# A change to a kernel

A Trainium2 kernel in raw Bass. Each change is traced through the code before it is run; then its result is given, and at the end why.

## The inputs

From the reference program:

~~~python
D_MODEL = 2048
BATCH = 1
SEQ = 512
DEPTH = 2
DEC_BATCH = 8
DEC_SEQ = 4
PAST_LEN = 4096
PAGE_SIZE = 128
PLE_DIM = 256
CONV_W = 4
EPS = 1e-6
N_EVEN = (DEPTH + 1) // 2
N_ODD = DEPTH // 2
DN_HEADS = 8
DN_DK = 128
DN_DV = 128
DN_W = DN_HEADS * DN_DV
DN_QKV = 2 * DN_HEADS * DN_DK + DN_W
DN_CHUNK = 64
GLA_HEADS = 4
GLA_DK = 128
GLA_DV = 256
GLA_KW = GLA_HEADS * GLA_DK
GLA_W = GLA_HEADS * GLA_DV
GLA_RANK = 16
GLA_GATE_NORM = 16.0
GLA_CHUNK = 16
AB_SIZES = (DN_QKV, DN_HEADS, DN_HEADS, DN_W, GLA_KW, GLA_KW, GLA_W, GLA_RANK, GLA_W)
AB_IN = sum(AB_SIZES)
AB_OUT = DN_W + GLA_W
SSD_HEADS = 16
SSD_HEADDIM = 64
SSD_W = SSD_HEADS * SSD_HEADDIM
SSD_GROUPS = 4
SSD_STATE = 64
SSD_XBC = SSD_W + 2 * SSD_GROUPS * SSD_STATE
SSD_CHUNK = 64
LRU_W = 1024
LRU_BLOCKS = 16
LRU_BS = LRU_W // LRU_BLOCKS
LRU_C = 8.0
CD_SIZES = (SSD_W, SSD_XBC, SSD_HEADS, LRU_W, LRU_W)
CD_IN = sum(CD_SIZES)
CD_OUT = SSD_W + LRU_W
kernel_name = 'hybrid_deltanet_gla_ssd_rglru_step'
~~~

The reference program's inputs, by name, type and shape:

~~~text
x_prompt: float32 [1, 512, 2048]
x_sample: float32 [8, 4, 2048]
state_dn: float32 [1, 8, 8, 128, 128]
state_dn_conv: float32 [1, 8, 3, 3072]
state_gla: float32 [1, 8, 4, 128, 256]
state_ssd: float32 [1, 8, 16, 64, 64]
state_ssd_conv: float32 [1, 8, 3, 1536]
state_lru: float32 [1, 8, 1024]
state_lru_conv: float32 [1, 8, 3, 1024]
p_prompt: float32 [2, 1, 512, 256]
p_sample: float32 [2, 8, 4, 256]
norm_g: float32 [2, 2048]
final_norm: float32 [2048]
ab_w_in: float32 [1, 2048, 7200]
dn_conv_w: float32 [1, 4, 3072]
dn_a_log: float32 [1, 8]
dn_dt_bias: float32 [1, 8]
dn_norm: float32 [1, 128]
gla_wa2: float32 [1, 16, 512]
gla_ba: float32 [1, 512]
gla_norm: float32 [1, 256]
ab_w_out: float32 [1, 2048, 2048]
cd_w_in: float32 [1, 2048, 4624]
ssd_conv_w: float32 [1, 4, 1536]
ssd_conv_b: float32 [1, 1536]
ssd_a_log: float32 [1, 16]
ssd_dt_bias: float32 [1, 16]
ssd_d: float32 [1, 16]
ssd_norm: float32 [1, 1024]
lru_conv_w: float32 [1, 4, 1024]
lru_conv_b: float32 [1, 1024]
lru_wa: float32 [1, 16, 64, 64]
lru_ba: float32 [1, 1024]
lru_wx: float32 [1, 16, 64, 64]
lru_bx: float32 [1, 1024]
lru_lambda: float32 [1, 1024]
cd_w_out: float32 [1, 2048, 2048]
ple_w_proj: float32 [2, 256, 2048]
ple_norm: float32 [2, 2048]
ple_w_gate: float32 [2, 2048, 2048]
~~~

## The kernel

This version passes the check below. Parts that the changes do not touch are left out, as marked.

~~~python
from contextlib import ExitStack
import concourse.bass as bass
from concourse import mybir
F32, F32R, BF16, U16 = mybir.dt.float32, mybir.dt.float32r, mybir.dt.bfloat16, mybir.dt.uint16
ALU = mybir.AluOpType
ACT = mybir.ActivationFunctionType
P = 128
D_MODEL, SEQ, NB, LS = 2048, 512, 8, 4
NS = NB * LS
T = SEQ + NS
NT = SEQ // P
KT = D_MODEL // P
# ... lines 13 to 15 left out
GLA_H, GLA_KW, GLA_W, GLA_R = 4, 512, 1024, 16
SSD_H, SSD_W, SSD_G, SSD_N = 16, 1024, 4, 64
SSD_XBC = SSD_W + 2 * SSD_G * SSD_N
LRU_W = 1024
TAPS = 4
HALF = T // 2
D0 = SEQ - HALF
# ... lines 23 to 72 left out
LEAD = {"dn": lambda h: 36 - 2 * max(0, h - 1), "gla": lambda h: (34, 28, 24, 20)[h], "bc": lambda _: 4,
        "ssd": lambda p: 30 - 2 * p, "lru": lambda j: (16, 14, 13, 12, 11, 10, 10, 10)[j]}
EARLY, LAST_GROUP = (14, 14), 22
PER_UNIT = {"dn_ln": 3, "dn_kb": 2, "dn_x": 6, "dn_tt": 6, "dn_u": 5, "dn_s": 4, "gl_at": 8, "gl_v": 2, "gl_o1": 2,
            "gl_snew": 2, "gl_um": 1, "gl_ed": 7, "gl_E": 7, "gl_qkt": 7, "gl_osq": 2, "sp_D": 2, "bc_b": 2,
            "bc_cb": 4, "tail_copied": 1, "nrm_ln": 1}
UNITS = [("ab_rows", 0)] + [("dn", h) for h in range(DN_H)] + [("gla", h) for h in range(GLA_H)] + [("ab_tail", 0)]
UNITS_CD = [("cd_rows", 0), ("bc", 0)] + [("ssd", p) for p in range(SSD_H // 2)] + \
           [("lru", j) for j in range(LRU_W // P)] + [("cd_tail", 0)]
def group_table():
    order, count = [], {}
    def add(unit, name, reader, value):
        order.append((unit, name, reader, value))
    def once(unit, name, reader):
        count[reader] = count.get(reader, 0) + 1
        add(unit, name, reader, count[reader])
    for t in range(NT + 1):
        if t == NT:
            once(("setup", 0), "pv", "in_copied")
        for i in range(2):
            once(("setup", 0), f"x{t}{i}", "in_copied")
    once(("norm", 0), "n", "nrm_ln")
    once(("setup", 0), "h0", "in_copied")
    once(("setup", 0), "h1", "in_copied")
    for unit in UNITS:
        kind, h = unit
        if kind == "ab_rows":
            once(unit, "c0", "rows_copied")
        if kind == "dn":
            for n, r, i in dn_groups():
                add(unit, n, r, PER_UNIT.get(r, 1) * h + i)
        if kind == "gla":
            for n, r, i in gla_groups(h):
                add(unit, n, r, PER_UNIT.get(r, 1) * h + i)
        if kind == "ab_tail":
            for i in range(3):
                once(unit, f"t{i}", "tail_copied")
    for layer in range(2):
        if layer:
            for unit in UNITS_CD:
                kind, h = unit
                if kind == "cd_rows":
                    once(unit, "eg", "rows_copied")
                    once(unit, "c0", "rows_copied")
                if kind == "bc":
                    add(unit, "bt", "bc_b", 1)
                    add(unit, "bts", "bc_b", 2)
                    for g in range(4):
                        add(unit, f"cb{g}", "bc_cb", g + 1)
                if kind == "ssd":
                    for n, r, i in ssd_groups(h):
                        add(unit, n, r, h // 2 + 1 if r == "sp_ln" else PER_UNIT.get(r, 1) * h + i)
                if kind == "lru":
                    add(unit, "r", "lr_r", h + 1)
                    add(unit, "i", "lr_i", h + 1)
                if kind == "cd_tail":
                    for i in range(3):
                        once(unit, f"t{i}", "tail_copied")
        once(("norm", 1 + 2 * layer), "n", "nrm_ln")
        for i in range(2):
            add(("gate", layer), f"p{i}", "p_lo", (KT + 2) * layer + i + 1)
        for c in range(KT):
            if layer and c:
                once(("gate", layer), f"y{c - 1}", "out_copied")
            once(("gate", layer), f"g{c}", "gate_read")
        once(("norm", 2 + 2 * layer), "n", "nrm_ln")
        if layer:
# ... lines 140 to 146 stand in the diff
dn_nwk y_smp dn_u dn_um dn_s dn_gs dn_snew dn_osq dn_o1 dn_rstd dn_y
gl_q gl_abs gl_m gl_l gl_G gl_eg gl_kd gl_kf gl_qg gl_ed gl_E gl_qkt gl_at gl_kend gl_v gl_s gl_um gl_gs gl_snew gl_osq
gl_o1 gl_ln gl_rstd gl_y
bc_conv bc_silu bc_b bc_cb
sp_conv sp_silu sp_D sp_ebc sp_A sp_v sp_um sp_s sp_gs sp_snew sp_i sp_o sp_y sp_sq pair_sum sp_ln sp_rstd sp_out
lr_conv lr_r lr_i lr_a lr_t lr_sq lr_hs lr_y
tail_copied tail_made sp_sel ssd_stored y_stored0 y_stored1 p_loaded p_hi p_lo wp_loaded0 wp_loaded1 gate_sig gate_read gate_done out_copied tok_rstd out_dve out_act out_smp""".split()
PARAM_ROWS = {
    "norm_g": (0, 0, 32), "final_norm": (0, 32, 16), "ple_norm": (0, 48, 32), "ssd_norm": (0, 80, 8),
    "dn_conv_w": (1, 0, 96), "gla_ba": (1, 96, 4), "dn_norm": (1, 100, 1), "gla_norm": (1, 101, 2),
    "ssd_conv_w": (2, 0, 48), "ssd_conv_b": (2, 48, 12), "lru_conv_w": (2, 60, 32), "lru_conv_b": (2, 92, 8),
    "lru_ba": (2, 100, 8), "lru_bx": (2, 108, 8), "lru_lambda": (2, 116, 8)}
PARAM_DMAS = len(PARAM_ROWS) + 7
ROW_DMAS = 7
def as_rows(ap):
    if len(ap.shape) == 1:
        return ap.rearrange("(c x) -> c x", x=P)
    if len(ap.shape) == 2:
        return ap.rearrange("l (c x) -> (l c) x", x=P)
    return ap.rearrange("l t (c x) -> (l t c) x", x=P)
def trunk(nc, I, O):
    with ExitStack() as ctx:
        def sb(name, shape, dt=F32):
            return ctx.enter_context(nc.sbuf_tensor(name, shape, dt))
        S = {n: ctx.enter_context(nc.semaphore("s_" + n)) for n in SEMS}
        psd = [ctx.enter_context(nc.psum_tensor(f"psd{i}", [P, 1024], F32)) for i in range(2)]
        psw = [ctx.enter_context(nc.psum_tensor(f"psw{i}", [P, 1024], F32)) for i in range(2)]
        xh, xl = sb("xh", [P, KT, T], F32R), sb("xl", [P, KT, T], F32R)
        arena = sb("arena", [P, KT * T])
        KH = KT // 2
        QH, NW = KT // 4, 6
        NQ = KT // QH
        w_raw = sb("w_raw", [P, NW, QH, P])
        w_hi, w_lo = sb("w_hi", [P, NW, QH, P], F32R), sb("w_lo", [P, NW, QH, P], F32R)
        with nc.sbuf_tensor("raws", [P, 6 * T], F32) as raws:
            pass
        rawsR = sb("rawsR", [P, 6 * T], F32R)
        with nc.sbuf_tensor("mix", [P, 5 * T], F32) as mix:
            pass
        mixR = sb("mixR", [P, 5 * T], F32R)
        stage = mix[:, 3 * T:5 * T].rearrange("p (e t) -> p e t", e=2)
        extra = sb("extra", [P, 4 * T])
        sbuf = sb("states", [P, 2048])
        hist = sb("hist", [P, 44, 36])
        smp = sb("smp", [P, 4, NB, TAPS - 1 + LS])
        pv = sb("pv", [P, 3 * P])
        cols = sb("cols", [P, NT + 1, P])
        rowG, rowB, rowlr = (mix[:, T * i:T * i + T] for i in range(3))
        ident, ones = sb("ident", [P, P]), sb("ones", [P, P])
        cb16 = sb("cb16", [P, 14 * P + P + P + 32 + T + 8 * 32 + 8], BF16)
        c32 = sb("c32", [P, 6 * 32 + 2 + 4], BF16)
        masks = sb("masks", [P, CUT + NS], BF16)
        sel = sb("sel", [P, 2, 4, 32])
        cst = sb("cst", [P, 8])
        egt = sb("egt", [P, SSD_H * 12 + 8])
        small = sb("small", [P, 64])
        selp = sb("selp", [P, P], F32R)
        rowR, onehot = sb("rowR", [P, T], F32R), sb("onehot", [P, 2, SSD_H], F32R)
        rstd = sb("rstd", [P, T])
        wa2 = sb("wa2", [P, GLA_KW])
        C32 = c32[:, 0:6 * 32].rearrange("p (l j) -> p l j", l=6)
        mine2, mine4 = c32[:, 6 * 32:6 * 32 + 2], c32[0:64, 6 * 32 + 2:6 * 32 + 6]
# ... lines 209 to 218 left out
        hD = nc.dram_tensor("hT_scratch", [KT, P, T], F32, kind="Internal").ap()
        def pvc(name, i, n=1):
            col, row, _ = PARAM_ROWS[name]
# ... lines 222 to 247 left out
        def hT(c):
            return arena[:, T * c:T * (c + 1)]
# ... lines 250 to 258 left out
        GROUPS = group_table()
        NO = {(u, n): i for i, (u, n, _, _) in enumerate(GROUPS)}
# ... lines 261 to 280 left out
        staged = {}
        for units in (UNITS, UNITS_CD):
            tiles = [d for u in units for part in "xvz" for d in RAW.get((u, part), []) if d not in DIRECT]
            for i, d in enumerate(tiles):
                staged[d] = i
        count = [0, 0]
        for d in sorted(staged):
            e = sum(count) % 2
            count[e] += 1
            staged[d] = (staged[d], e, 16 * count[e])
# ... lines 291 to 294 left out
        for d, t in enumerate(TILES):
# ... lines 296 to 299 left out
            elif d - 1 not in (first["out0"], first["out1"]):
# ... lines 301 to 317 left out
        LAST = (("gla", GLA_H - 1), ("lru", LRU_W // P - 1))
        target, early = {}, {}
        for ph, units, into in (("ab", UNITS, "out0"), ("cd", UNITS_CD, "out1")):
            last = SL * (ROWS[ph] + 1)
            for i, u in enumerate(units):
# ... lines 323 to 326 left out
                mine = [n for (v, n, _, _) in GROUPS if v == u]
# ... lines 328 to 337 left out
        mine = [n for (v, n, _, _) in GROUPS if v == LAST[0]]
        for j, n in enumerate(mine):
            here, ahead = (target[LAST[0], m] - first_slice("out0") for m in (n, mine[min(j + 1, len(mine) - 1)]))
            early[LAST[0], n] = (0, max(0, min(KT - 2, ahead + 3, here + SL - 1)))
# ... lines 342 to 357 left out
        for u in UNITS + UNITS_CD:
# ... lines 359 to 362 left out
            if u in (LAST[0], ("lru", LRU_W // P - 2), LAST[1]):
# ... lines 364 to 382 left out
        for u in UNITS + UNITS_CD:
            if u[0] in ("dn", "bc", "ssd", "lru"):
                smp_of[u] = max(smp_of.values(), default=0) + (2 if u[0] == "bc" else 1)
# ... lines 386 to 391 left out
        def y_sample(c):
            flat, i = (hist, c) if c < OUT_AT else (stage, c - OUT_AT)
# ... lines 394 to 406 left out
        def _(sp):
            def load_x(t):
                _, n = tok(t)
# ... lines 410 to 414 left out
            for q in range(NQ * len(TILES)):
                name, layer, starts, *_ = TILES[q // NQ]
# ... lines 417 to 429 left out
            for i, (flat, c0, c1) in enumerate(((hist, 0, P * OUT_AT), (stage, P * OUT_AT, D_MODEL))):
# ... lines 431 to 434 left out
        landed, count = [], [0] * NW
        for q in range(NQ * len(TILES)):
            count[q % NW] += 16 * len(TILES[q // NQ][2])
            landed.append(count[q % NW])
        @block.tensor
        def _(pe):
            at = [0]
            def dense_slice(n):
# ... lines 443 to 449 left out
                if head:
                    pe.wait_ge(S["x_hi"], KT * ph + k + 1)
                if k % QH == 0:
                    pe.wait_ge(S["lo_ready"], q + 1)
                out = psd[d % 2]
                for i, (w, x) in enumerate(((w_hi, xh), (w_lo, xh), (w_hi, xl))):
                    if head and i == 2:
                        pe.wait_ge(S["x_ready"], KT * ph + k + 1)
                    for half in range(2):
                        mm = pe.matmul(out[:, D0 + HALF * half:D0 + HALF * (half + 1)], w[:, r, k % QH, :],
# ... lines 460 to 466 left out
            def group(u, name):
# ... lines 468 to 470 left out
                if g >= 2:
                    _, _, reader, value = GROUPS[g - 2]
# ... lines 473 to 535 left out
            def norm(i):
                W = group(("norm", i), "n")
                pe.wait_ge(S["sq_added"], i + 1)
# ... lines 539 to 761 left out
            def ssd(p):
# ... lines 763 to 808 left out
                if p % 2:
                    W = group(u, "n")
                    pe.wait_ge(S["pair_sum"], GLA_H + p // 2 + 1)
                    all_tokens(W, ones[:, :], stage[:, 0, :], start=True, stop=True).then_inc(S["work_ready"], 1)
# ... lines 813 to 829 left out
            def y_transposes(c):
                W = group(("gate", 1), f"y{c}")
                pe.wait_ge(S["y_done"], c + 1)
                to_token_major(W, extra[:, T * (c % 2):T * (c % 2) + T]).then_inc(S["work_ready"], 1)
            def token_norm():
                W = group(("norm", 4), "n")
                pe.wait_ge(S["sq_summed"], 4 * (KT - 2))
                last = T * (2 + (KT - 1) % 2)
                for i, sums in enumerate((sbuf[:, T:2 * T], extra[:, last:last + T])):
                    if i:
                        pe.wait_ge(S["nrm_sq"], 4 * KT)
# ... lines 841 to 845 left out
            def gate(layer):
# ... lines 847 to 856 left out
                for c in range(KT):
# ... lines 858 to 862 left out
                    if c == 0:
                        _, _, reader, value = GROUPS[NO[u, "p1"]]
# ... lines 865 to 873 left out
            pe.wait_ge(S["dve_chain"], 1)
            for t in range(NT + 1):
                _, n = tok(t)
# ... lines 877 to 907 left out
            for u in UNITS:
                if u[0] == "ab_rows":
                    columns_of_rows(u)
                elif u[0] == "dn":
                    dn(u[1])
                elif u[0] == "gla":
# ... lines 914 to 922 left out
            for u in UNITS_CD:
# ... lines 924 to 929 left out
                elif u[0] == "bc":
                    bc()
                elif u[0] == "ssd":
                    ssd(u[1])
                elif u[0] == "lru":
# ... lines 935 to 944 left out
        def _(act):
            at, chained, stores, split, loaded = [0], [0], [0], [0, 0], [0, 0]
            def link(ins):
                chained[0] += 1
                ins.then_inc(S["act_chain"], 1)
                act.wait_ge(S["act_chain"], chained[0])
# ... lines 951 to 955 left out
            def store_tile(d):
                stores[0] = d + 1
                if d in staged:
                    i, e, n = staged[d]
                    act.wait_ge(S[f"dense_read{d % 2}"], d // 2 + 1)
                    act.dma_start(uT[i], stage[:, e, :]).then_inc(S[f"stage_stored{e}"], 16)
# ... lines 962 to 987 left out
            def square(i, c, before=None):
# ... lines 989 to 991 left out
                elif i:
# ... lines 993 to 995 left out
                if c >= 3:
                    act.wait_ge(S["sq_summed"], (KT - 2) * (i - 1) + c - 2)
                dst = sbuf[:, T:2 * T] if c == 0 else extra[:, T * (2 + c % 2):T * (3 + c % 2)]
                act.activation(dst, hT(c), ACT.Square).then_inc(S["nrm_sq"], 1)
            def norm(i):
                W = group(("norm", i), "n")
                rstd_of(W, rstd[:, :], 1.0 / D_MODEL, i + 1, S["nrm_rstd"], S["nrm_ln"])
            def hi_part(ph, c, y=None):
# ... lines 1004 to 1006 left out
                if src is None:
                    act.copy(xh[:, c, :], y).then_inc(S["x_hi"], 1)
                else:
                    act.mul(xh[:, c, :], hT(c), src[:, c:c + 1]).then_inc(S["x_hi"], 1)
# ... lines 1011 to 1019 left out
            def rows_ab():
# ... lines 1021 to 1023 left out
                act.wait_ge(S["h_stored"], 48)
# ... lines 1025 to 1052 left out
            def dn(h):
# ... lines 1054 to 1075 left out
                for n, _, _ in dn_groups()[5:21]:
# ... lines 1077 to 1093 left out
                act.wait_ge(S["z_loaded"], zloads[u])
                act.activation(z, z, ACT.Silu).then_inc(S["dn_z"], 1)
# ... lines 1096 to 1115 left out
            def gla(h):
# ... lines 1117 to 1142 left out
                if u == LAST[0]:
                    skip(u, "o0")
                act.wait_ge(S["z_loaded"], zloads[u])
                act.activation(raws[:, 4 * T:6 * T], raws[:, 4 * T:6 * T], ACT.Silu).then_inc(S["gl_z"], 1)
# ... lines 1147 to 1174 left out
            def ssd(p):
# ... lines 1176 to 1189 left out
                act.activation(raw_tile(u, "z"), raw_tile(u, "z"), ACT.Silu).then_inc(S["cd_z"], 1)
# ... lines 1191 to 1201 left out
                act.activation(stage[:, e, :], extra[:, 1024 + T * e:1024 + T * (e + 1)], ACT.Square).then_inc(S["sp_sq"], 1)
# ... lines 1203 to 1205 left out
            def lru(j):
# ... lines 1207 to 1218 left out
                if u != LAST[1]:
# ... lines 1220 to 1224 left out
                def gate_of(n):
                    fill(SL * (RAW[("lru", n), "z"][0] + 1) + 2)
                    act.wait_ge(*evicted(("lru", n), "z"))
                    act.activation(raw_tile(("lru", n), "z"), raw_tile(("lru", n), "z"), ACT.Silu).then_inc(S["cd_z"], 1)
                if u == LAST[1]:
# ... lines 1230 to 1235 left out
                elif not x_before_z(j):
# ... lines 1237 to 1246 left out
            def y_load(layer, k):
                nb = Y_BUFS[layer]
                if k == 0:
                    act.wait_ge(S["out_stored"], stored[LAST[0]] if layer == 0 else stored["lru", 6])
                if k == 3 and layer == 0:
                    act.wait_ge(S["gl_qkt"], 7 * GLA_H)
                if k >= nb:
                    act.wait_ge(S["x_ready"], KT * (1 + 3 * layer) + k - nb + 1)
# ... lines 1255 to 1258 left out
            def y_parts(layer, to):
                while split[layer] < to:
# ... lines 1261 to 1266 left out
                    elif layer == 0:
# ... lines 1268 to 1321 left out
            def y_copy(c):
                W = group(("gate", 1), f"y{c}")
                act.wait_ge(S["nrm_sq"], 3 * KT + c + 1)
                act.copy(hT(c)[:, 0:SEQ], W[:, 0:SEQ])
                act.copy(y_sample(c), W[0:NS, SEQ:SEQ + P]).then_inc(S["out_copied"], 1)
            def token_scales():
# ... lines 1328 to 1330 left out
                act.activation(token_rstd(NT, NS), W[0:NS, NT:NT + 1], ACT.Ln, bias=cst[0:NS, 0:1], scale=1.0 / D_MODEL)\
                   .then_inc(S["nrm_ln"], 1)
                act.wait_ge(S["nrm_ln"], 5)
# ... lines 1334 to 1342 left out
            act.wait_ge(S["dve_chain"], 1)
            act.wait_ge(S["pool_chain"], 1)
            u = ("setup", 0)
            for t in range(NT + 1):
                c0, n = tok(t)
                if t == NT:
# ... lines 1349 to 1351 left out
                    act.copy(pv[:, 2 * P:2 * P + 124], W[:, 2 * P:2 * P + 124]).then_inc(S["in_copied"], 1)
                for i in range(2):
                    W = group(u, f"x{t}{i}")
                    dst = arena[:, :].rearrange("p (c t) -> p c t", c=KT)[:, 8 * i:8 * i + 8, c0:c0 + n]
                    act.copy(dst, W[:, :].rearrange("p (c t) -> p c t", c=8)[:, :, 0:n]).then_inc(S["in_copied"], 1)
            split_hi(0)
            act.wait_ge(S["in_copied"], X_COPIED)
# ... lines 1359 to 1372 left out
            act.copy(hist[:, 0:24, 0:24], W[:, 0:768].rearrange("p (i r) -> p i r", i=24)[:, :, 0:24]).then_inc(S["in_copied"], 1)
            W = group(u, "h1")
            act.copy(hist[:, 24:36, 0:24], W[:, 0:288].rearrange("p (i r) -> p i r", i=12))
            act.copy(hist[:, 36:44, 0:32], W[:, 512:768].rearrange("p (i r) -> p i r", i=8)).then_inc(S["in_copied"], 1)
            for u in UNITS:
# ... lines 1378 to 1380 left out
                elif u[0] == "dn":
                    dn(u[1])
                elif u[0] == "gla":
# ... lines 1384 to 1395 left out
            for u in UNITS_CD:
                if u[0] == "cd_rows":
                    d = ROWS["cd"]
                    fill(SL * (d + 1) + 2)
                    act.wait_ge(S["h_stored"], 128)
# ... lines 1401 to 1409 left out
                elif u[0] == "bc":
                    bc()
                elif u[0] == "ssd":
                    ssd(u[1])
                elif u[0] == "lru":
# ... lines 1415 to 1425 left out
        def _(dve):
            at, chained, evac, split, used = [0], [0], [0], [0, 0], set()
            def go(ins):
                chained[0] += 1
                ins.then_inc(S["dve_chain"], 1)
            def wait_chain():
                dve.wait_ge(S["dve_chain"], chained[0])
# ... lines 1433 to 1439 left out
            def evacuate(d):
# ... lines 1441 to 1445 left out
                if d in DIRECT:
                    dst = raws[:, T * DIRECT[d]:T * DIRECT[d] + T]
                    u, part = TILES[d][4], TILES[d][5]
                    if u in CD:
                        m = CD.index(u)
                        assert m < 2 or (CD[m - 2], part) in used
                        if part == "x":
                            dve.wait_ge(S["x_read"], max(1, m))
                if d in staged:
                    _, e, n = staged[d]
                    dst = stage[:, e, :]
                    if n > 16:
                        dve.wait_ge(S[f"stage_stored{e}"], n - 16)
                if d in (first["ab"], first["cd"]):
                    dve.wait_ge(S["nrm_rstd"], 1 if d == first["ab"] else 3)
                dve.tensor_tensor(dst, psd[d % 2][:, D0:D0 + T], rstd[:, :], ALU.mult)\
# ... lines 1462 to 1484 left out
            def lo_part(ph, c, y=None):
                dve.wait_ge(S["x_hi"], KT * ph + c + 1)
                src = norm_scale(ph)
                if src is None:
                    dve.tensor_tensor(xl[:, c, :], y, xh[:, c, :].bitcast(F32), ALU.subtract).then_inc(S["x_ready"], 1)
                else:
                    dve.scalar_tensor_tensor(xl[:, c, :], hT(c), src[:, c:c + 1], xh[:, c, :].bitcast(F32), ALU.mult,
                                             ALU.subtract).then_inc(S["x_ready"], 1)
# ... lines 1493 to 1500 left out
            def token_scales():
                W = group(("gate", 1), f"y{KT - 1}")
                dve.wait_ge(S["nrm_sq"], 4 * KT)
                dve.tensor_copy(hT(KT - 1)[:, 0:SEQ], W[:, 0:SEQ])
# ... lines 1505 to 1512 left out
                for flat, n in ((hist, P * OUT_AT), (stage, P * (KT - OUT_AT))):
                    ys = flat[0:NS].rearrange("p a b -> p (a b)")[:, 0:n]
                    dve.tensor_scalar(ys, ys, token_rstd(NT, NS), None, ALU.mult).then_inc(S["out_smp"], 1)
            def conv_tap(tiles, tap, samples, wcol, bcol, dst, done, src=0):
                if tap:
                    wait_chain()
                for i in tiles:
# ... lines 1520 to 1528 left out
                    elif samples and tap == TAPS - 1 and i == tiles[-1]:
# ... lines 1530 to 1600 left out
            def rows_ab():
                base = SL * (ROWS["ab"] + 1) + 2
                fill(base)
                dve.wait_ge(S["h_stored"], 48)
# ... lines 1605 to 1623 left out
            def rows_cd():
                base = SL * (ROWS["cd"] + 1) + 2
                fill(base)
                dve.wait_ge(S["h_stored"], 128)
# ... lines 1628 to 1646 left out
            def dn(h):
# ... lines 1648 to 1693 left out
                if h == 0:
                    dve.wait_ge(S["h_stored"], 64)
# ... lines 1696 to 1761 left out
                dve.wait_ge(S["dn_z"], h + 1)
# ... lines 1763 to 1768 left out
            def gla(h):
# ... lines 1770 to 1845 left out
                for e in range(2):
                    W = group(u, f"o{e}")
                    dve.wait_ge(S["gl_osq"], 2 * h + e + 1)
                    dve.wait_ge(S["gl_z"], h + 1)
# ... lines 1850 to 1886 left out
            def ssd(p):
# ... lines 1888 to 1952 left out
                dve.wait_ge(S["cd_z"], p + 1)
                dve.tensor_tensor(y, t1, raw_tile(u, "z"), ALU.mult).then_inc(S["sp_y"], 1)
                used.add((u, "z"))
                if e2:
                    dve.wait_ge(S["sp_sq"], p + 1)
                    dve.tensor_tensor(stage[:, 0, :], stage[:, 0, :], stage[:, 1, :], ALU.add).then_inc(S["pair_sum"], 1)
# ... lines 1959 to 1969 left out
            def lru(j):
                u = ("lru", j)
                def conv_x(n):
                    used.add((("lru", n), "x"))
                    fill(SL * (RAW[("lru", n), "x"][0] + 1) + 2)
                    dve.wait_ge(*evicted(("lru", n)))
                    conv((0,), lambda i, w: pvc("lru_conv_w", 8 * w + n), lambda i: pvc("lru_conv_b", n),
                         lambda i: lru_slot(n, 0), smp_of["lru", n], S["lr_conv"], src=2 * (n % 2))
                if j == 0:
                    fill(target[u, "start"])
                    conv_x(0)
                x_first = x_before_z(j)
                skip(u, "r")
                skip(u, "i")
                if x_first:
                    conv_x(j + 1)
                if j:
                    free(("lru", j - 1))
                xc, y, ig, a, th, b, hs = (lru_slot(j, i) for i in range(7))
                dve.wait_ge(S["lr_a"], j + 1)
                go(dve.tensor_tensor(ig, ig, xc, ALU.mult))
                link(dve.tensor_tensor(b, a, a, ALU.mult))
                link(dve.scalar_tensor_tensor(b, b, 1.0, th, ALU.add, ALU.mult))
                dve.tensor_scalar(b, b, 1e-30, None, ALU.max).then_inc(S["lr_t"], 1)
                starts = a[:, SEQ:T].rearrange("p (b i) -> p b i", b=NB)[:, :, 0]
                bs = b[:, SEQ:T].rearrange("p (b i) -> p b i", b=NB)[:, :, 0]
                link(dve.tensor_tensor(small[:, 32:40], starts, hist[:, 36 + j, 24:32], ALU.mult))
                go(dve.memset(a[:, 0:1], 0.0))
                go(dve.memset(starts, 0.0))
                if u != LAST[1]:
                    fill(lru_middle(j))
                    if not x_first:
                        conv_x(j + 1)
                else:
                    y_parts(1, 4)
                dve.wait_ge(S["lr_sq"], j + 1)
                link(dve.tensor_tensor(b, b, ig, ALU.mult))
                link(dve.tensor_tensor(bs, bs, small[:, 32:40], ALU.add))
                dve.tensor_tensor_scan(hs, a, b, 0.0, ALU.mult, ALU.add).then_inc(S["lr_hs"], 1)
                def gated(n):
                    dve.wait_ge(S["lr_hs"], n + 1)
                    fill(SL * (RAW[("lru", n), "z"][0] + 1) + 2)
                    dve.wait_ge(S["cd_z"], SSD_H // 2 + n + 1)
                    dve.tensor_tensor(lru_slot(n, 1), lru_slot(n, 6), raw_tile(("lru", n), "z"), ALU.mult).then_inc(S["lr_y"], 1)
                    used.add((("lru", n), "z"))
                if u == LAST[1]:
                    gated(j - 1)
                    y_parts(1, 6)
                    fill(first_slice("out1") + 2)
                    y_parts(1, 11)
                    gated(j)
                    y_parts(1, KT - 2)
                elif not x_first:
                    gated(j)
            def y_parts(layer, to):
                while split[layer] < to:
                    k = split[layer]
                    lo_part(1 + 3 * layer, k, y_source(layer, k))
                    split[layer] += 1
            def out_proj(layer):
                for c in range(KT):
                    d = first[f"out{layer}"] + c
                    if c < KT - 1:
                        fill(SL * (d + 1))
# ... lines 2034 to 2042 stand in the diff
            def proj_lo(layer, c):
                dve.wait_ge(S["p_hi"], (KT + 2) * layer + c + 3)
                dve.tensor_tensor(wp_lo[:, c % 2], wp[:, c % 2], wp_hi[:, c % 2].bitcast(F32), ALU.subtract)\
                   .then_inc(S["p_lo"], 1)
            def gate(layer):
                u = ("gate", layer)
                for c in range(KT):
                    d = first[f"gate{layer}"] + c
                    if c < KT - 1 or layer:
                        fill(SL * (d + 1))
                    else:
                        last_tile(3)
                    dve.wait_ge(S["slice_done"], SL * (d + 1))
                    if c == 0:
                        dve.wait_ge(S["nrm_rstd"], 2 * layer + 2)
                    else:
                        dve.wait_ge(S["gate_done"], KT * layer + c)
                    e = extra[:, T * (c % 2):T * (c % 2) + T]
                    if layer and c >= 2:
                        dve.wait_ge(S["work_ready"], NO[u, f"y{c - 2}"] + 1)
                    dve.tensor_tensor(e, psd[d % 2][:, D0:D0 + T], rstd[:, :], ALU.mult)\
                       .then_inc(S[f"dense_read{d % 2}"], 1)
                    if c == 0:
                        group(u, "p1")
                        for i in range(2):
                            dve.wait_ge(S["p_hi"], (KT + 2) * layer + i + 1)
                            dve.tensor_tensor(p_lo[:, i, :], psw[NO[u, f"p{i}"] % 2][:, 0:T], p_hi[:, i, :].bitcast(F32),
                                              ALU.subtract).then_inc(S["p_lo"], 1)
                        proj_lo(layer, 0)
                    W = group(u, f"g{c}")
                    dve.wait_ge(S["gate_sig"], KT * layer + c + 1)
                    dve.tensor_tensor(e, e, W[:, WT], ALU.mult).then_inc(S["gate_read"], 1)
                    dve.wait_ge(S["gate_read"], KT * layer + c + 1)
                    dve.tensor_tensor(hT(c), hT(c), e, ALU.add).then_inc(S["gate_done"], 1)
                    if c + 1 < KT:
                        proj_lo(layer, c + 1)
                    if layer:
                        dve.wait_ge(S["gate_done"], KT + c + 1)
                        dve.tensor_scalar(e, hT(c), pvc("final_norm", c), None, ALU.mult).then_inc(S["y_done"], 1)
                if layer == 0:
                    dve.wait_ge(S["gate_done"], KT)
                    lo_part(3, KT - 1)
            dve.memset(ones[:, :], 1.0)
            dve.memset(cst[:, 0:1], EPS)
            go(dve.memset(cst[:, 1:2], 1.0))
            go(dve.memset(rowR[:, :].bitcast(F32), 0.0))
            go(dve.memset(onehot[:, :, :].bitcast(F32), 0.0))
            wait_chain()
            dve.wait_ge(S["consts_loaded"], 16)
            for base in range(0, P, 32):
                go(dve.tensor_copy(onehot[base:base + SSD_H, base // 64, :], ident[base:base + SSD_H, base:base + SSD_H]))
            dve.wait_ge(S["pool_chain"], 1)
            def square_sum(t, i):
                _, n = tok(t)
                x = [src[0:n, 4 * P * (i - c0 // 4):4 * P * (i - c0 // 4) + 4 * P] for src, c0, c1 in x_parts(t)
                     if c0 <= 4 * i < c1][0]
                at_s = 4 * t + i
                link(dve.tensor_tensor_reduce(rstd[0:n, 0:4 * P], x, x, 1.0, 0.0, ALU.mult, ALU.add,
                                              small[0:n, at_s:at_s + 1]))
            for t in range(NT):
                dve.wait_ge(S[f"xy_loaded{t}"], 16 * len(x_parts(t)))
                for i in range(4):
# ... lines 2105 to 2107 left out
            for c in range(KT):
# ... lines 2109 to 2115 left out
                if c == 12:
# ... lines 2117 to 2121 left out
                    dve.tensor_scalar(small[:, 41:42], cst[:, 1:2], 1.0, None, ALU.mult).then_inc(S["sq_added"], 1)
# ... lines 2123 to 2145 left out
            for u in UNITS:
# ... lines 2147 to 2149 left out
                elif u[0] == "dn":
                    dn(u[1])
                elif u[0] == "gla":
# ... lines 2153 to 2157 left out
            for u in UNITS_CD:
# ... lines 2159 to 2162 left out
                elif u[0] == "bc":
                    bc()
                elif u[0] == "ssd":
                    ssd(u[1])
                elif u[0] == "lru":
# ... lines 2168 to 2174 left out
        def _(pool):
            chained, reads = [0], [0]
            def link(ins):
                chained[0] += 1
                ins.then_inc(S["pool_chain"], 1)
                pool.wait_ge(S["pool_chain"], chained[0])
            def load_raws(u, part="x"):
                tiles = RAW[u, part]
                n, at = len(tiles), sum(len(RAW.get((u, p), [])) for p in "xvz"["xvz".index(part)::-1][1:])
                for e in range(2):
                    last = [staged[d][2] for d in tiles if staged[d][1] == e]
                    if last:
                        pool.wait_ge(S[f"stage_stored{e}"], last[-1])
                i = staged[tiles[0]][0]
# ... lines 2189 to 2202 left out
                        ins.then_inc(S["smp_ready"], 1)
                    else:
                        link(ins)
                for i in range(n):
                    x = raws[:, T * (src + i):T * (src + i) + T]
                    if tile(i) < 36:
                        tails(x, tile(i), 1 if u[0] in ("bc", "ssd") and i == n - 1 else 0)
            def tails(x, tile, last):
                link(pool.tensor_copy(hist[:, tile, 0:3], x[:, SEQ - 3:SEQ]))
                ins = pool.tensor_copy(hist[:, tile, 3:27].rearrange("p (b r) -> p b r", b=NB),
                                       x[:, SEQ:T].rearrange("p (b s) -> p b s", b=NB)[:, :, 1:])
                if last:
                    reads[0] += 1
                    ins.then_inc(S["x_read"], 1)
                    pool.wait_ge(S["x_read"], reads[0])
                else:
                    link(ins)
            pool.memset(selp[:, :].bitcast(F32), 0.0)
            pool.memset(small[:, :], 0.0)
            link(pool.memset(hist[:, :, :], 0.0))
            for name, (col, row, n) in PARAM_ROWS.items():
                pool.dma_start(cols[row:row + n, col, :], as_rows(I[name])).then_inc(S["params_loaded"], 16)
            pool.wait_ge(S["in_copied"], X_COPIED)
            arena3 = arena[:, :].rearrange("p (c t) -> p c t", c=KT)
            def store_h(q):
                pool.dma_start(hD[4 * q:4 * q + 4].rearrange("c p t -> p c t"), arena3[:, 4 * q:4 * q + 4])\
                    .then_inc(S["h_stored"], 16)
            for q in range(3):
                store_h(q)
            pool.wait_ge(S["sq_added"], 1)
            dnc = I["state_dn_conv"][0].rearrange("b r c -> (b r) c")
            for dst, c0 in ((raws[0:24, 3 * T:3 * T + 1536], 0), (sbuf[0:24, 0:1024], 1536), (extra[0:24, SSD_XBC:SSD_XBC + 512], 2560)):
                pool.dma_start(dst, dnc[:, c0:c0 + dst.shape[1]]).then_inc(S["params_loaded"], 16)
            pool.dma_start(extra[0:24, 0:SSD_XBC], I["state_ssd_conv"][0].rearrange("b r c -> (b r) c"))\
                .then_inc(S["params_loaded"], 16)
            pool.dma_start(sbuf[0:24, 1024:2048], I["state_lru_conv"][0].rearrange("b r c -> (b r) c"))\
                .then_inc(S["params_loaded"], 16)
            pool.dma_start(sbuf[24:32, 1024:2048], I["state_lru"][0]).then_inc(S["params_loaded"], 16)
            pool.dma_start(cb16[:, :], I["cb"]).then_inc(S["params_loaded"], 16)
            pool.dma_start(small[0:DN_H, 0:1], I["dn_dt_bias"].rearrange("a h -> h a"), allow_slow_non_contiguous=True).then_inc(S["rows_loaded"], 16)
            pool.dma_start(small[0:DN_H, 1:2], I["dn_a_log"].rearrange("a h -> h a"), allow_slow_non_contiguous=True).then_inc(S["rows_loaded"], 16)
            pool.dma_start(small[0:SSD_H, 10:11], I["ssd_dt_bias"].rearrange("a h -> h a"), allow_slow_non_contiguous=True).then_inc(S["rows_loaded"], 16)
            pool.dma_start(small[0:SSD_H, 11:12], I["ssd_a_log"].rearrange("a h -> h a"), allow_slow_non_contiguous=True).then_inc(S["rows_loaded"], 16)
            for e in range(2):
                pool.dma_start(egt[64 * e:64 * e + 64, SSD_H * 12:SSD_H * 12 + 8],
                               I["ssd_d"].rearrange("a (p e) -> e a p", e=2)[e].partition_broadcast(64), allow_slow_non_contiguous=True)\
                    .then_inc(S["rows_loaded"], 16)
            pool.dma_start(wa2[64:64 + GLA_R, :], I["gla_wa2"][0]).then_inc(S["rows_loaded"], 16)
            pool.wait_ge(S["h_stored"], 48)
            store_h(3)
            def add_square(i, c):
                acc = sbuf[:, T:2 * T]
                pool.wait_ge(S["nrm_sq"], KT * (i - 1) + c + 1)
                if c > 1:
                    pool.wait_ge(S["sq_summed"], (KT - 2) * (i - 1) + c - 1)
                pool.tensor_tensor(acc, acc, extra[:, T * (2 + c % 2):T * (3 + c % 2)], ALU.add)\
                    .then_inc(S["sq_summed"] if c < KT - 1 else S["sq_added"], 1)
            def norm(i):
                if i % 2:
                    for c in range(1, KT):
                        add_square(i, c)
            def load_h(layer):
# ... lines 2265 to 2271 stand in the diff
                wp = raws[:, 2368:2880].rearrange("p (s k n) -> p s k n", s=2, k=2)
                pool.dma_start(ptok[:, 0:NT, :], I["p_prompt"][layer, 0].rearrange("(t p) c -> p t c", p=P))\
                    .then_inc(S["p_loaded"], 16)
                pool.dma_start(ptok[0:NS, NT, :], I["p_sample"][layer].rearrange("b s c -> (b s) c")).then_inc(S["p_loaded"], 16)
                for c in range(KT):
                    if c >= 2:
                        pool.wait_ge(S["gate_read"], KT * layer + c - 1)
                        pool.wait_ge(S["p_lo"], (KT + 2) * layer + c + 1)
                    pool.dma_start(wp[:, c % 2], I["ple_w_proj"][layer, :, P * c:P * c + P]
                                   .rearrange("(k p) n -> p k n", p=P)).then_inc(S[f"wp_loaded{c % 2}"], 16)
                    if c >= 3:
                        add_square(2 * layer + 2, c - 2)
                    if layer == 0 and c % 4 == 1 and c > 4:
                        pool.wait_ge(S["gate_done"], c - 1)
                        store_h(c // 4 - 1)
                add_square(2 * layer + 2, KT - 2)
                if layer == 0:
                    add_square(2, KT - 1)
            def dn(h):
                u = ("dn", h)
                if h == 0:
                    pool.wait_ge(S["in_copied"], X_COPIED + 2)
                    sample_rows(u, 3, lambda i: 8 * i + h)
                load_raws(u, "z")
                pool.wait_ge(S["out_stored"], stored[u])
                pool.dma_start(sbuf[:, 0:1024].rearrange("p (b e) -> p b e", b=NB),
                               I["state_dn"][0, :, h].rearrange("b d e -> d b e")).then_inc(S["s_loaded"], 16)
                pool.wait_ge(S["s_loaded"], sloads[u])
                pool.wait_ge(S["dn_at"], h + 1)
                ge = slot(5)[:, SEQ:T].rearrange("p (b i) -> p b i", b=NB)[:, :, LS - 1:LS].broadcast_to([P, NB, P])
                pool.tensor_tensor(sbuf[:, 1024:2048].rearrange("p (b e) -> p b e", b=NB),
                                   sbuf[:, 0:1024].rearrange("p (b e) -> p b e", b=NB), ge, ALU.mult).then_inc(S["dn_gs"], 1)
                if h + 1 < DN_H:
                    load_raws(("dn", h + 1))
                    sample_rows(("dn", h + 1), 3, lambda i: 8 * i + h + 1)
                else:
                    load_raws(("gla", 0))
                pool.wait_ge(S["dn_snew"], h + 1)
                pool.dma_start(O["dn_s"][0, :, h].rearrange("b d e -> d b e"),
                               sbuf[:, 1024:2048].rearrange("p (b e) -> p b e", b=NB)).then_inc(S["out_stored"], 16)
                pool.wait_ge(S["dn_s"], 4 * h + 4)
                pool.dma_start(O["dn_p"][0, 0, h], extra[:, 640 + 384:640 + 512]).then_inc(S["out_stored"], 16)
                pool.wait_ge(S["dn_y"], h + 1)
                pool.dma_start(yT[h], slot(9)).then_inc(S["out_stored"], 16)
            def gla(h):
                u = ("gla", h)
                if h:
                    pool.wait_ge(S["gl_o1"], 2 * h)
                load_raws(u, "v")
                pool.wait_ge(S["out_stored"], stored[u])
                Sb = sbuf[:, :].rearrange("p (b e) -> p b e", b=NB)
                pool.dma_start(Sb, I["state_gla"][0, :, h].rearrange("b d e -> d b e")).then_inc(S["s_loaded"], 16)
                load_raws(u, "z")
                pool.wait_ge(S["s_loaded"], sloads[u])
                pool.wait_ge(S["gl_eg"], h + 1)
                pool.wait_ge(S["work_ready"], NO[u, "ys"] + 1)
                ge = slot(4)[:, SEQ:T].rearrange("p (b i) -> p b i", b=NB)[:, :, LS - 1:LS].broadcast_to([P, NB, 256])
# ... lines 2329 to 2334 stand in the diff
                if u == LAST[0]:
                    return
                pool.wait_ge(S["gl_y"], h + 1)
                pool.dma_start(yT[8 + 2 * h:10 + 2 * h].rearrange("c p t -> p c t"),
                               slot(9, 2).rearrange("p (c t) -> p c t", c=2)).then_inc(S["out_stored"], 16)
            def ssd(p):
                u = ("ssd", p)
                pb = SSD_N * (p // 2 % 2)
                hp = slice(pb, pb + SSD_N)
                if p:
                    pool.wait_ge(S["sp_ebc"], p)
                else:
                    pool.wait_ge(S["bc_conv"], 2)
                    sample_rows(u, 1, lambda i: 24)
                for base in (0, 32):
                    ins = pool.tensor_copy(selp[base:base + SSD_H, :].rearrange("p (h e) -> p h e", h=2),
                                           ident[base:base + SSD_H, base + 2 * p:base + 2 * p + 2].unsqueeze(2)
                                           .broadcast_to([SSD_H, 2, SSD_N]))
                    if base:
                        ins.then_inc(S["sp_sel"], 1)
                        pool.wait_ge(S["sp_sel"], p + 1)
                    else:
                        link(ins)
                pool.wait_ge(S["out_stored"], stored[u])
                if p:
                    pool.wait_ge(S["sp_y"], p)
                Sin = sbuf[hp, 0:1024].rearrange("p (b h e) -> p b h e", b=NB, h=2)
                for i in range(2):
                    pool.dma_start(Sin[:, :, i, :], I["state_ssd"][0, :, 2 * p + i].rearrange("b n e -> n b e"))\
                        .then_inc(S["s_loaded"], 16)
                pool.wait_ge(S["sp_conv"], p + 1)
                if p + 1 < SSD_H // 2:
                    sample_rows(("ssd", p + 1), 1, lambda i: 24 + p + 1, src=2 * ((p + 1) % 2))
                else:
                    sample_rows(("lru", 0), 1, lambda i: 36)
                    pool.wait_ge(S["smp_ready"], smp_of["lru", 0])
                pool.wait_ge(S["s_loaded"], sloads[u])
                Sn = sbuf[hp, 1024:2048].rearrange("p (b h e) -> p b h e", b=NB, h=2)
                for i in range(2):
                    eg = egt[hp, 12 * (2 * p + i) + 4:12 * (2 * p + i) + 12].unsqueeze(2).broadcast_to([SSD_N, NB, SSD_N])
                    ins = pool.tensor_tensor(Sn[:, :, i, :], Sin[:, :, i, :], eg, ALU.mult)
                    if i:
                        ins.then_inc(S["sp_gs"], 1)
                    else:
                        link(ins)
                pool.wait_ge(S["sp_snew"], p + 1)
                for i in range(2):
                    pool.dma_start(O["ssd_s"][0, :, 2 * p + i].rearrange("b n e -> n b e"), Sn[:, :, i, :])\
                        .then_inc(S["ssd_stored"], 16)
                pool.wait_ge(S["sp_s"], p + 1)
                pool.dma_start(O["ssd_p"][0, 0, 2 * p:2 * p + 2].rearrange("h n e -> n h e"),
                               arena[hp, 8000 + 512:8000 + 640].rearrange("p (h e) -> p h e", h=2)).then_inc(S["out_stored"], 16)
                pool.wait_ge(S["ssd_stored"], 32 * (p + 1))
                if p % 2:
                    pool.wait_ge(S["sp_out"], p // 2 + 1)
                    pool.dma_start(yT[p - 1:p + 1].rearrange("c p t -> p c t"),
                                   extra[:, 1024:1024 + 2 * T].rearrange("p (c t) -> p c t", c=2)).then_inc(S["out_stored"], 16)
            def load_blocks(j):
                bd = wa2[:, 256 * (j % 2):256 * (j % 2) + 256].rearrange("p (i n) -> p i n", i=2)
                for i, name in enumerate(("lru_wa", "lru_wx")):
                    for b in range(2):
                        pool.dma_start(bd[64 * b:64 * b + 64, i, 64 * b:64 * b + 64], I[name][0, 2 * j + b])\
# ... lines 2397 to 2413 left out
            for u in UNITS:
                if u[0] == "dn":
                    dn(u[1])
                elif u[0] == "gla":
                    gla(u[1])
                elif u[0] == "ab_tail":
# ... lines 2420 to 2433 left out
            for u in UNITS_CD:
# ... lines 2435 to 2437 left out
                elif u[0] == "ssd":
# ... lines 2439 to 2442 left out
                elif u[0] == "lru":
                    lru(u[1])
                elif u[0] == "cd_tail":
# ... lines 2446 to 2466 left out
            pool.wait_ge(S["h_stored"], 128)
# ... lines 2468 to 2502 left out
def kernel(**inputs):
# ... lines 2504 to 2517 left out
    return tuple(r.results[0][f"out_{name}_dram"] for name, _ in _OUTS)
~~~

## The check

Each version is built for the chip and then run in the instruction-level simulator with its race detector on. The run must end, and the outputs must be finite and agree with the reference within bounds. A version can fail by a data race, a semaphore race, a deadlock, NaN or inf, wrong values, a read of memory that it has not written, or a refusal by the build. The simulator fills memory that was never written with NaN and refuses most reads of bytes that still belong to an earlier tile.

## Change 1, to the kernel above

~~~diff
--- before.py
+++ after.py
@@ -140,7 +140,7 @@
             once(("gate", layer), f"y{KT - 1}", "out_copied")
     return order
 SEMS = """w_landed0 w_landed1 w_landed2 w_landed3 w_landed4 w_landed5 hi_ready lo_ready slice_done dense_read0 dense_read1 stage_stored0 stage_stored1
-act_chain dve_chain pool_chain work_ready in_copied nrm_sq nrm_ln nrm_rstd x_hi x_ready y_done h_loaded0 h_loaded1 h_loaded2 h_loaded3 z_loaded dn_z gl_z cd_z x_read sq_added sq_summed
+act_chain dve_chain pool_chain work_ready in_copied nrm_sq nrm_ln nrm_rstd x_hi x_ready y_done h_first h_loaded0 h_loaded1 h_loaded2 h_loaded3 z_loaded dn_z gl_z cd_z x_read sq_added sq_summed
 consts_loaded params_loaded rows_loaded xy_loaded0 xy_loaded1 xy_loaded2 xy_loaded3 xy_loaded4 xy_loaded5 h_stored
 rows_copied rows_act rows_dve rows_ready rows_split eg_rows u_loaded v_loaded s_loaded out_stored
 smp_ready dn_conv dn_silu dn_sq dn_ln dn_rs dn_eg dn_kb dn_D dn_at dn_tt1 dn_qkt dn_kend dn_bv dn_x dn_tt
@@ -2034,9 +2034,11 @@
                     else:
                         last_tile(2 + 3 * layer)
                     dve.wait_ge(S["slice_done"], tile_end(d))
-                    if c % 4 == 0:
+                    if layer == 0 and c < 2:
+                        dve.wait_ge(S["h_first"], 16)
+                    elif c % 4 == 0 or c == 2:
                         dve.wait_ge(S[f"h_loaded{c // 4}"], 16 * (layer + 1))
-                    dve.tensor_tensor(hT(c), hT(c), psd[d % 2][:, D0:D0 + T], ALU.add)\
+                    dve.tensor_tensor(hT(c), stage[:, c, :] if layer == 0 and c < 2 else hT(c), psd[d % 2][:, D0:D0 + T], ALU.add)\
                        .then_inc(S[f"dense_read{d % 2}"], 1)
                 lo_part(2 + 3 * layer, KT - 1)
                 fill(first_slice(f"gate{layer}"))
@@ -2265,7 +2267,8 @@
                 pool.wait_ge(S["out_stored"], stored["ab_tail", 0] if layer == 0 else stored["cd_tail", 0])
                 pool.wait_ge(S["x_ready"], KT * (2 + 3 * layer))
                 for q in range(4):
-                    pool.dma_start(arena3[:, 4 * q:4 * q + 4], hD[4 * q:4 * q + 4].rearrange("c p t -> p c t"))\
+                    c = 2 if layer == 0 and q == 0 else 4 * q
+                    pool.dma_start(arena3[:, c:4 * q + 4], hD[c:4 * q + 4].rearrange("c p t -> p c t"))\
                         .then_inc(S[f"h_loaded{q}"], 16)
             def load_p(layer):
                 ptok = raws[:, 0:1280].rearrange("p (t c) -> p t c", t=NT + 1)
@@ -2329,6 +2332,11 @@
                 pool.tensor_tensor(Sb, Sb, ge, ALU.mult).then_inc(S["gl_gs"], 1)
                 if h + 1 < GLA_H:
                     load_raws(("gla", h + 1))
+                if u == LAST[0]:
+                    for e in range(2):
+                        pool.wait_ge(S[f"stage_stored{e}"], max(n for _, b, n in staged.values() if b == e))
+                    pool.wait_ge(S["h_stored"], 64)
+                    pool.dma_start(stage, hD[0:2].rearrange("c p t -> p c t")).then_inc(S["h_first"], 16)
                 pool.wait_ge(S["gl_snew"], 2 * h + 2)
                 pool.dma_start(O["gla_s"][0, :, h].rearrange("b d e -> d b e"), Sb).then_inc(S["out_stored"], 16)
                 pool.dma_start(O["gla_p"][0, 0, h], extra[:, 768:1024]).then_inc(S["out_stored"], 16)
~~~

### Trace

Step 1. The hunks.
- SEMS: adds `h_first`.
- `out_proj` on the Vector queue: for layer 0, c of 0 and 1, the wait becomes `h_first` >= 16 and the first addend becomes `stage[:, c, :]`. The `h_loaded` wait is now at c of 0, 4, 8, 12 and also 2. The destination stays `hT(c)`.
- `load_h` on the Pool queue: for layer 0, q of 0, the load covers tiles 2 and 3 instead of 0 to 3.
- `gla` on the Pool queue: in `LAST[0]` = ("gla", 3), waits on both `stage_stored` semaphores and `h_stored` >= 64, then a DMA of hD tiles 0 and 1 into `stage`.

Step 2. Semaphore supply. The list, counted by line, is 13 + 23 + 10 + 10 + 16 + 11 + 20 + 4 + 4 + 18 + 8 + 19 = 156 with `h_first`. The Trainium skill's overview gives 256 per core. That is the core's count, of which some are reserved; the list likely fits.

Step 3. Shapes and legality. `stage` is `mix[:, 3 * T:5 * T]` viewed as [128, 2, 544]; `hD[0:2]` rearranged is [128, 2, 544], fp32 on both sides. The add takes one SBUF input, `stage[:, c, :]`, and one PSUM input, `psd[d % 2][:, D0:D0 + T]`, and writes SBUF. One PSUM tensor input is allowed. No space is added.

Step 4. Are hD tiles 0 and 1 written before the new read? `store_h` runs for q of 0, 1, 2; after `h_stored` >= 48, q of 3 raises it to 64. The next stores are in `load_p`, later on the same queue. The wait of 64 therefore means all four stores landed, and tiles 0 and 1 are the original h.

Step 5. Is `stage` free at the new DMA? Staged tiles go Vector write, then `act.dma_start(uT[i], stage[:, e, :])` raising `stage_stored{e}`. The new wait takes the largest n per e over all of `staged`. If any tile of UNITS_CD were staged, that value could come only after out_proj, giving a cycle. `DIRECT` is built in lines left out. The printed code points to no staged cd tile: `evacuate` writes ssd and lru tiles to `raws` under `u in CD`, and ACT in `ssd` writes squares into `stage[:, e, :]`. The bc tiles cannot be settled from the print. For the ab tiles, Pool's `load_raws(u, "z")` has already waited on gla 3's own staged tiles, so the wait should be met.

Step 6. Can one increment stand for another on `stage_stored{e}`? Tile n is evacuated only after `stage_stored{e}` >= n - 16, so only one store per e is in flight. `h_first` has one DMA and full count 16. Both are clean.

Step 7. Counts on `h_loaded0`. Layer 0: c of 2 waits for 16, the single DMA into tiles 2 and 3. Layer 1: c of 0 waits for 32, and c of 2 repeats it. c of 4 waits on `h_loaded1`, c of 12 on `h_loaded3`. Each tile loaded has a wait before its add.

Step 8. What did the old wait at c of 0 carry besides the data? `load_h` opens with `pool.wait_ge(S["out_stored"], stored["ab_tail", 0] ...)` and `x_ready` >= 32. So the old add into hT(0) came after every output store counted there. The new path has `slice_done`, `h_first`, `stage_stored` and `h_stored`; none of them counts `out_stored`. Two orders must be replaced: that of arena tiles 0 and 1, and that of whatever follows the add.

Step 9. Arena tiles 0 and 1. The first out0 tile ends only after all 16 k, whose slices need `x_ready`, so the y splits that read the arena are done. The printed arena-reading stores before the add in layer 0 are `store_h`, which `h_stored` >= 64 covers, and `yT` from slot(9); the first `y_load` waits for `stored[LAST[0]]`. No printed reader of tiles 0 and 1 remains. The tail unit's buffers are left out.

Step 10. What follows the add? Norm 1 squares hT(c) on ACT: `dst = sbuf[:, T:2 * T] if c == 0 else extra[...]`. For c of 0 it writes sbuf columns 544 to 1087. What else holds these bytes? In `gla`, `Sb = sbuf[:, :]` is all 2048 columns, and for h of 3 the Pool queue issues, after `gl_snew` >= 8, `pool.dma_start(O["gla_s"][0, :, h]..., Sb).then_inc(S["out_stored"], 16)`. That DMA reads columns 544 to 1087.

Step 11. Does any printed line order that read before the square? `stored[u]` is waited on at the start of a unit, before sbuf is reloaded, so it counts stores of earlier units. ACT's `y_load` wait, `stored[LAST[0]]`, therefore excludes gla 3's own store. `stored["ab_tail", 0]` is the first value that includes it, and it is waited on in `load_h`. Before the change the chain was store done, `out_stored`, `load_h`, `h_loaded0`, the add at c of 0, then ACT's square. Now the add waits on `h_first`, whose DMA is issued before the `gla_s` store in Pool order. So `h_first` says nothing of that later store, and the DMA page says that the ordering a kernel author has is the completion semaphore.

Step 12. Other routes. `gl_snew` orders Vector's write of Sb before the store, not the store's completion. ACT's `square` has lines 989 to 991 and 993 to 995 left out, and its tail code too; a wait on `out_stored` there would close this. The printed square waits only on `sq_summed`, and only from c of 3. Tile 1's square goes to `extra[:, 3 * T:4 * T]`, columns 1632 to 2175, clear of the `gla_p` store at 768 to 1023. Tile 2's square follows `h_loaded0`, hence `out_stored`. So c of 0 alone is exposed.

Step 13. Later use of `stage`. ACT's ssd squares come after gate 0, long after the adds at c of 0 and 1. The layer 0 y buffers are in lines left out.

Step 14. Weighing. The data values, counts and operands hold up. The fault found is the lost order between the `gla_s` store of head 3 reading sbuf and ACT's first square of norm 1 writing columns 544 to 1087. A race detector judges that by order, whatever the timing. The bc staging question is a weaker deadlock risk, and unseen waits on ACT could still save the version. The forecast is a data race on sbuf.

Verdict before the run: it fails with a data race (chance of passing: 27 in 100).

### Result

The version passed the check.

## Why change 1 passed

A near version deadlocked:

~~~text
DeadlockException: Deadlock detected!
simulate(): machine quiescent with 5 timeline(s) still parked — deadlock:
  Core 0: PL is stuck at I-30950 (EventSemaphore, just before kernel.py:2339): s_stage_stored0 (Sem111) is 432 and must be >= 27904. Everything found on this core that adds to it has run; ACT I-23680 (DMACopy, kernel.py:961) is the last in program order.
  Core 0: DVE is stuck at I-28145 (EventSemaphore, just before kernel.py:2041): s_slice_done (Sem108) is 940 and must be >= 942. PE I-10775 (Matmult, kernel.py:459) would add 1, but comes 30 instructions after I-10741, where PE is stuck; 1587 more instructions would add to it.
[cut]
~~~

From that version to this one:

~~~diff
--- before.py
+++ after.py
@@ -2335,5 +2335,5 @@
                 if u == LAST[0]:
                     for e in range(2):
-                        pool.wait_ge(S[f"stage_stored{e}"], 16 * count[e])
+                        pool.wait_ge(S[f"stage_stored{e}"], max(n for _, b, n in staged.values() if b == e))
                     pool.wait_ge(S["h_stored"], 64)
                     pool.dma_start(stage, hD[0:2].rearrange("c p t -> p c t")).then_inc(S["h_first"], 16)
~~~

The easiest break is the guard before the DMA into `stage`: it can be met only if it asks `stage_stored{e}` for no more than the total of staged stores. `max(n for _, b, n in staged.values() if b == e)` takes that from `staged`, whose entries hold `16 * count[e]` as it stood when each tile was counted.

The near version asked `16 * count[e]`. By then `landed, count = [], [0] * NW` had rebound `count` to the weight-load totals, filled by `count[q % NW] += 16 * len(...)`. The message shows it: 27904 = 16 × 1744, while `s_stage_stored0` is 432 = 16 × 27 and everything that adds to it has run. Pool stops before `h_first`, and the other engines park; Vector stands at `s_slice_done` 940 of 942. The rule is Python name binding, from the code, confirmed by the message.

Since every increment had run, no cd tile adds to `stage_stored0` later, so the passing wait, 432 for e = 0, can be met. `h_stored` >= 64 covers the four stores of h, and one DMA with one 16 count feeds `h_first`. The order of the `gla_s` store before ACT's first square is not visible in print; the pass shows no race there in the simulator, and likely a wait in lines left out gives it.

On a chip. No chip run of this version is shown, and a pass in the simulator leaves that open.

The trace in hindsight. Steps 10 to 12 found a real overlap, columns 544 to 1087 of `sbuf`, but step 14 turned an order not seen into one lost. Step 12 allowed that a wait on `out_stored` in lines left out would close it, yet step 14 named the order as lost. The printed `def square(i, c, before=None)` and its `elif i:` show that an earlier branch and a hook exist in that very function, so the absence of a wait was never established. The passing run reports no such race, so the end of step 12, that c of 0 is exposed, does not hold either.

Step 8 is too broad: `slice_done` does carry part of `out_stored`, because the y tiles it needs come through `y_load`, which waits for `stored[LAST[0]]` at k of 0. Step 11 uses that wait without correcting step 8.

Step 5 left a staged bc tile as a weaker risk; the near run's 432 with all increments done settles it for e = 0. It read the `max` correctly; `count`, which has another meaning by then, does not occur in the line that it traced. The count of 156 semaphores in step 2 is right.

To carry over. When a new wait takes its target from a Python variable, check what that name is bound to where the engine's code is generated, and compare the target with the semaphore's total increments. When a wait is moved, an overlap is a race only once every remaining order is excluded, not merely unseen.
